# A change to a kernel

A Trainium2 kernel in Tile. Each change is traced through the code before it is run; then its result is given, and at the end why.

## The inputs

From the reference program:

~~~python
D_MODEL = 1024
BATCH = 1
SEQ = 512
DEPTH = 1
DEC_BATCH = 1
DEC_SEQ = 1024
PAST_LEN = 128
HEAD_DIM = 64
N_Q_HEADS = 8
N_KV_HEADS = 2
GROUP = N_Q_HEADS // N_KV_HEADS
ATTN_W = N_Q_HEADS * HEAD_DIM
KV_W = N_KV_HEADS * HEAD_DIM
POOL_WINDOWS = (2, 4, 8, 16)
POOL_CH = 128
POOL_W = POOL_CH * len(POOL_WINDOWS)
MIX_W = ATTN_W + POOL_W
IN_W = ATTN_W + 2 * KV_W + POOL_W
D_FF = 4 * D_MODEL
PLE_DIM = 256
GRID_W = 64
ROPE_THETA = 10000.0
ROPE_PAIRS = HEAD_DIM // 4
Q_BLOCK = 128
EPS = 1e-6
kernel_name = "hybrid_gqa_pool_encoder"
_drawn_inputs = setup_inputs
def setup_inputs(seed: int = 0) -> dict:
    key = jax.random.key(seed)
    ks = jax.random.split(key, 20)
    f32 = jnp.float32
    def nrm(k, shape, scale):
        return jax.random.normal(k, shape, f32) * scale
    def gain(k, shape):
        return 1.0 + 0.05 * jax.random.normal(k, shape, f32)
    return {
        "x_prompt": nrm(ks[0], (BATCH, SEQ, D_MODEL), 1.0),
        "x_sample": nrm(ks[1], (DEC_BATCH, DEC_SEQ, D_MODEL), 1.0),
        "p_prompt": nrm(ks[2], (DEPTH, BATCH, SEQ, PLE_DIM), 1.0),
        "p_sample": nrm(ks[3], (DEPTH, DEC_BATCH, DEC_SEQ, PLE_DIM), 1.0),
        "norm_mix_g": gain(ks[4], (DEPTH, D_MODEL)),
        "w_in": nrm(ks[5], (DEPTH, D_MODEL, IN_W), D_MODEL ** -0.5),
        "q_norm_g": gain(ks[6], (DEPTH, HEAD_DIM)),
        "k_norm_g": gain(ks[7], (DEPTH, HEAD_DIM)),
        "w_pool": nrm(ks[8], (DEPTH, len(POOL_WINDOWS), POOL_CH, POOL_CH), POOL_CH ** -0.5),
        "pool_scale": gain(ks[9], (DEPTH, POOL_W)),
        "w_out": nrm(ks[10], (DEPTH, MIX_W, D_MODEL), MIX_W ** -0.5),
        "norm_mlp_g": gain(ks[11], (DEPTH, D_MODEL)),
        "w_up": nrm(ks[12], (DEPTH, D_MODEL, D_FF), D_MODEL ** -0.5),
        "w_down": nrm(ks[13], (DEPTH, D_FF, D_MODEL), D_FF ** -0.5),
        "norm_ple_g": gain(ks[14], (DEPTH, D_MODEL)),
        "w_ple_gate": nrm(ks[15], (DEPTH, D_MODEL, D_MODEL), D_MODEL ** -0.5),
        "w_ple_proj": nrm(ks[16], (DEPTH, PLE_DIM, D_MODEL), PLE_DIM ** -0.5),
        "final_norm_g": gain(ks[17], (D_MODEL,)),
    }
def setup_inputs(seed=0):
    import zlib
    import numpy as np
    out = dict(_drawn_inputs(seed))
    spreads = {}
    factors = {'q_norm_g': 8.0, 'k_norm_g': 8.0, 'norm_ple_g': 24.969}
    for name, (base, spread) in spreads.items():
        noise = np.random.default_rng([zlib.crc32(name.encode()), seed]).standard_normal(out[name].shape)
        drawn = base * np.exp(spread * noise) if base else spread * noise
        out[name] = __import__('jax').numpy.asarray(drawn.astype(out[name].dtype))
    for name, factor in factors.items():
        out[name] = (out[name] * factor).astype(out[name].dtype)
    return out
~~~

## The kernel

This version passes the check below. Parts that the changes do not touch are left out, as marked.

~~~python
import math
from collections import deque
from contextlib import ExitStack
import concourse.bass as bass
import concourse.tile as tile
from concourse import mybir
from concourse._compat import with_exitstack
F32 = mybir.dt.float32
F32R = mybir.dt.float32r
AF = mybir.ActivationFunctionType
ALU = mybir.AluOpType
AX = mybir.AxisListType
PSUM = bass.MemoryType.PSUM
DRAM = bass.MemoryType.DRAM
NOSYNC = mybir.DependencyInfo(mybir.DependencyClass.NoSync, mybir.DependencyReason.DATA)
P = 128
D = 1024
KD = D // P
EPS = 1e-6
NQ, NKV, HD = 8, 2, 64
NH = NQ + NKV
WINDOWS = (2, 4, 8, 16)
PAD = 8
SEQS = ((0, 8), (8, 4))
NT = 12
NF = 32
CH = 512
SLOT = 2 * (CH + 2 * PAD)
NSLOT = 49
@with_exitstack
def encoder_layer(ctx, tc, xT, xn, xr, pT, w1, w2, w_pool, w_out, w_up, w_down, w_gate, w_proj,
# ... lines 32 to 34 left out
    ve, sc, gp, sy = nc.vector, nc.scalar, nc.gpsimd, nc.sync
    class pe:
        @staticmethod
        def matmul(*a, **k):
            last_pe[0] = nc.tensor.matmul(*a, **k).ins
        @staticmethod
        def transpose(*a, **k):
            last_pe[0] = nc.tensor.transpose(*a, **k).ins
    def load(dst, src):
        ins = sy.dma_start(dst, src).ins
        if last_pe[0] is not None:
            tc.add_manual_dep(ins, last_pe[0].name, NOSYNC, reason="not before its turn")
    def as32(ap):
        return ap.bitcast(F32)
    def flat(ap):
        return as32(ap).rearrange("p a b -> p (a b)" if len(ap.shape) == 3 else "p a b c -> p (a b c)")
    const = ctx.enter_context(tc.tile_pool(name="const", bufs=1))
    small = ctx.enter_context(tc.tile_pool(name="small", bufs=4))
    slots = ctx.enter_context(tc.tile_pool(name="slots", bufs=NSLOT))
    dram = ctx.enter_context(tc.tile_pool(name="dram", bufs=1, space=DRAM))
    pst = ctx.enter_context(tc.tile_pool(name="pst", bufs=2, space=PSUM))
    eng = mybir.EngineType
    ctx.enter_context(tc.manual_schedule(engines={eng.PE, eng.Activation, eng.DVE, eng.Pool}))
    def slot(shape, dt, name):
        n = math.prod(shape[1:])
        full = slots.tile([P, SLOT], dt, tag="s", name=name)
        v = full[:, 0:n]
        if len(shape) == 3:
            v = v.rearrange("p (a b) -> p a b", a=shape[1])
        elif len(shape) == 4:
            v = v.rearrange("p (a b c) -> p a b c", a=shape[1], b=shape[2])
        return v
    def tp_ps(name):
        return pst.tile([P, CH], F32, tag="tp", name=name)
    def psum_tags(**tags):
        pool = tc.alloc_tile_pool(name="ps_" + "_".join(tags), bufs=1, space=PSUM, reuse_waits="tile")
        def get(tag, name):
            return pool.tile([P, tags[tag][0] * CH], F32, tag=tag, name=name, bufs=tags[tag][1])
        return get, pool.release
    mhalf = const.tile([P, NH], F32, name="mhalf")
    gp.memset(mhalf, -0.5)
    def rstd_of(ss, eps, name, n=1):
        r = small.tile([P, NH], F32, tag="rstd", name=name, bufs=6)
        gp.tensor_scalar(r[:, :n], ss[:, :n], eps, None, op0=ALU.add)
        gp.tensor_tensor(r[:, :n], r[:, :n], mhalf[:, :n], op=ALU.pow)
        return r
    def three(a, b):
        return ((a[0], b[0]), (a[0], b[1]), (a[1], b[0]))
    qs_d = [dram.tile([P, NQ * P], F32, name=f"qs_d{t}") for t in range(NT)]
    yT_d = [[dram.tile([P, D], F32, name=f"yT_d{c}_{g}") for g in range(4)] for c in range(3)]
    ps, ps_free = psum_tags(z=(3, 2))
    xt, W1, W2 = {}, {}, {}
    def load_x(t, parts=(slice(0, KD),)):
        raw = slot([P, KD, P], F32, f"xt{t}")
        for part in parts:
            load(raw[:, part], xT[t][:, part])
        return raw
    def split_x(t, raw, part=slice(0, KD)):
        if part.start == 0:
            xt[t] = [slot([P, KD, P], F32R, f"x{t}_{i}") for i in range(2)]
        hi, lo = (x[:, part] for x in xt[t])
        sc.copy(hi, raw[:, part])
        ve.tensor_tensor(lo, raw[:, part], as32(hi), op=ALU.subtract)
    def load_xn(t):
        nat = slot([P, D], F32, f"xn{t}")
        load(nat, xn[t * P:(t + 1) * P, :])
        return nat
    def stat_x(t, nat):
        ss = small.tile([P, 1], F32, tag="ss", name=f"ssx{t}")
        sc.activation(nat, nat, AF.Square, scale=1.0 / math.sqrt(D), accum_out=ss)
        rx[t] = rstd_of(ss, EPS, f"rx{t}")
    rx = {}
    w2raw = {}
    gmix_sb = const.tile([P, KD], F32, name="gmix_sb")
    def load_w(k):
        raw = slot([P, D], F32, f"w1r{k}")
        load(raw, w1[k])
        if k % 2 == 0:
            w2raw[k // 2] = slot([P, 2, 256], F32, f"w2r{k}")
            load(w2raw[k // 2], w2[k // 2])
            w2t = slot([P, 2, 2, 256], F32R, f"w2_{k}")
            W2[k], W2[k + 1] = [[w2t[:, b, i] for i in range(2)] for b in range(2)]
        W1[k] = [slot([P, D], F32R, f"w1_{k}_{i}") for i in range(2)]
        return raw, w2raw[k // 2][:, k % 2]
    def split_w(k, raws):
        g = gmix_sb[:, k:k + 1]
        for r, W in zip(raws, (W1[k], W2[k])):
            sc.activation(W[0], r, AF.Copy, scale=g)
            ve.scalar_tensor_tensor(W[1], r, g, as32(W[0]), op0=ALU.mult, op1=ALU.subtract)
    load(gmix_sb, g_mix)
    head, tail = slice(0, 2), slice(2, KD)
    x0 = load_x(0, (head,))
    raws = [load_w(0)]
    load(x0[:, tail], xT[0][:, tail])
    raws += [load_w(1)]
    x1 = load_x(1)
# ... lines 131 to 133 left out
    for k in range(1, KD):
        if k + 1 < KD:
            raws.append(load_w(k + 1))
        split_w(k, raws[k])
        if k == 1:
# ... lines 139 to 142 left out
    stat_x(1, n1)
    id_sb = const.tile([P, P], F32, name="id_sb")
    load(id_sb, ident)
    gple_sb = const.tile([P, KD], F32, name="gple_sb")
    load(gple_sb, g_ple)
    gmlp_sb = const.tile([P, KD], F32, name="gmlp_sb")
    load(gmlp_sb, g_mlp)
    gfin_sb = const.tile([P, KD], F32, name="gfin_sb")
    load(gfin_sb, g_fin)
    mean_sb = const.tile([P, 1], F32, name="mean_sb")
    gp.memset(mean_sb, 1.0 / D)
    ones_sb = const.tile([P, P], F32R, name="ones_sb")
    gp.memset(as32(ones_sb), 1.0)
    gp.tensor_scalar(ones_sb, as32(ones_sb), 1.0, 1.0, op0=ALU.mult, op1=ALU.mult)
    psc_sb = const.tile([P, 4], F32, name="psc_sb")
    load(psc_sb, p_scale)
    edge_sb = const.tile([P, 4, 2 * PAD], F32, name="edge_sb")
    load(edge_sb, edge)
    csr = slot([P, 2, 8, 32], F32, "csr")
    load(csr, cs)
    tab = {}
    for nm, g in (("q", q_g), ("k", k_g)):
        graw = small.tile([P, HD], F32, tag="graw", name=f"g{nm}", bufs=2)
        load(graw, g)
        if nm == "k":
            gp.tensor_scalar(graw, graw, 8.0, None, op0=ALU.mult)
        tb = slot([P, 2, 8, HD], F32, f"tab{nm}")
        for i in range(2):
            gp.tensor_tensor(
                tb[:, i].rearrange("p a (b c) -> p a b c", b=2),
                graw.rearrange("p (b c) -> p b c", b=2).unsqueeze(1).to_broadcast([P, 8, 2, 32]),
                csr[:, i].unsqueeze(2).to_broadcast([P, 8, 2, 32]), op=ALU.mult)
            tab[nm, i] = tb[:, i]
    def transpose4(dst, src):
        for i in range(4):
            pe.transpose(dst[:, i * P:(i + 1) * P], src[:, i * P:(i + 1) * P], id_sb)
    zs = {}
    def mm_k(t, k):
        if k == 0:
            zs[t] = ps("z", f"z{t}")
        z = zs[t]
        for i, (x_, w_) in enumerate(((0, 0), (0, 1), (1, 0))):
            st, sp = (k == 0 and i == 0), (k == KD - 1 and i == 2)
            x = xt[t][x_][:, k, :]
            pe.matmul(z[:, 0:512], x, W1[k][w_][:, 0:512], start=st, stop=sp)
            pe.matmul(z[:, 512:1024], x, W1[k][w_][:, 512:1024], start=st, stop=sp)
            pe.matmul(z[:, 1024:1280], x, W2[k][w_], start=st, stop=sp)
    ks, vs, uT = {}, {}, {}
    def start_chunk(c):
        ks[c] = [slot([P, NKV, CH], F32R, f"ks{c}_{i}") for i in range(2)]
        vs[c] = slot([P, 4, NKV, P], F32R, f"vs{c}")
    def start_u(c):
        two = [slot([P, 2, CH + 2 * PAD], F32, f"uT{c}{i}") for i in range(2)]
        uT[c] = two
        for i in range(2):
            if c != 1:
                gp.memset(two[i][:, :, 0:PAD], 0.0)
            if c != 0:
                gp.memset(two[i][:, :, PAD + CH:], 0.0)
    ev = {}
    def evac(t, s):
# ... lines 204 to 212 left out
        un, qd = s2[:, 0:512], s2[:, 512:1024].rearrange("p (h d) -> p h d", h=NQ)
        sc.activation(un, z[:, 768:1280], AF.Copy, scale=r)
        sc.activation(s1[:, 0:NH * HD], z[:, 0:NH * HD], AF.Copy, scale=r)
        vsrc = z[:, 640:768].rearrange("p (g d) -> p g d", g=NKV)
        sc.activation(vs[c][:, b, :, 0:HD], vsrc, AF.Copy, scale=r)
        ve.scalar_tensor_tensor(vs[c][:, b, :, HD:P], vsrc, r, as32(vs[c][:, b, :, 0:HD]),
                                op0=ALU.mult, op1=ALU.subtract)
        a = slot([P, NH, HD], F32, f"ra{t}")
        ve.tensor_tensor(a, qz, qz, op=ALU.mult)
        hs = small.tile([P, NH], F32, tag="hs", name=f"hs{t}", bufs=2)
        ve.tensor_reduce(hs, a, axis=AX.X, op=ALU.add)
# ... lines 224 to 227 left out
        ve.tensor_tensor(qz, qz, hr.unsqueeze(2).to_broadcast([P, NH, HD]), op=ALU.mult)
# ... lines 229 to 235 left out
        def dup(ap):
            return ap.unsqueeze(2).to_broadcast([P, NKV, 2, 32])
# ... lines 238 to 243 left out
        up = tp_ps(f"up{t}")
# ... lines 245 to 256 left out
        _, qd, kd, _ = ev.pop(t)
# ... lines 258 to 279 left out
    gp.tensor_tensor(wp[1], wpr, as32(wp[0]), op=ALU.subtract)
    def pool_window(c, g):
        w, W_ = WINDOWS[g], CH + 2 * PAD
        src = uT[c][g // 2][:, g % 2]
        ab = slot([P, 2, W_], F32, f"win{c}{g}")
        cur, oth = ab[:, 0], ab[:, 1]
        lo, hi, h = 1, W_, 1
        gp.tensor_tensor(cur[:, lo:hi], src[:, lo - 1:hi - 1], src[:, lo:hi], op=ALU.add)
        yield
        while 2 * h < w:
            lo, hi = lo + h, hi - h
            gp.tensor_tensor(oth[:, lo:hi], cur[:, lo - h:hi - h], cur[:, lo + h:hi + h], op=ALU.add)
            cur, oth, h = oth, cur, 2 * h
            yield
        for at, e, here in ((PAD, 0, c != 1), (PAD + CH - h, PAD, c != 0)):
            if here:
                gp.tensor_tensor(cur[:, at:at + h], cur[:, at:at + h], edge_sb[:, g, e:e + h], op=ALU.mult)
        dd = cur[:, PAD:PAD + CH]
        gp.tensor_scalar(dd, dd, 1.0 / w, 1.0, op0=ALU.mult, op1=ALU.mult)
        yield
        gp.tensor_tensor(dd, dd, src[:, PAD:PAD + CH], op=ALU.subtract)
        yield
        dhl = slot([P, 2, CH], F32R, f"dhl{c}{g}")
        gp.tensor_scalar(dhl[:, 0], dd, 1.0, 1.0, op0=ALU.mult, op1=ALU.mult)
        yield
        gp.tensor_tensor(dhl[:, 1], dd, as32(dhl[:, 0]), op=ALU.subtract)
        products.append((c, g, dhl))
    products, windows = [], deque()
    def pool_step():
        while windows:
            try:
                return next(windows[0])
            except StopIteration:
                windows.popleft()
                return
    def pool_product(c, g, dhl):
        py = tp_ps(f"py{c}{g}")
        for i, (w_, d_) in enumerate(three([w[:, g, :] for w in wp], [dhl[:, 0], dhl[:, 1]])):
            pe.matmul(py, w_, d_, start=i == 0, stop=i == 2)
        y = slot([P, 2, CH], F32R, f"y{c}{g}")
        sc.activation(y[:, 0], py, AF.Copy, scale=psc_sb[:, g:g + 1])
        ve.scalar_tensor_tensor(y[:, 1], py, psc_sb[:, g:g + 1], as32(y[:, 0]), op0=ALU.mult, op1=ALU.subtract)
        sy.dma_start(yT_d[c][g], flat(y))
    qsb = {}
    def load_q(t):
        qsb[t] = slot([P, NQ, P], F32R, f"qb{t}")
        load(as32(qsb[t]).rearrange("p h t -> p (h t)"), qs_d[t])
# ... lines 327 to 371 left out
    WO = {}
    hT = {}
    def load_wo(k):
        WO[k] = slot([P, D], F32, f"wor{k}")
        load(WO[k], w_out[k * P:(k + 1) * P, :])
    def split_wo(k):
        raw, WO[k] = WO[k], [slot([P, D], F32R, f"wo{k}_{i}") for i in range(2)]
        sc.copy(WO[k][0], raw)
        gp.tensor_tensor(WO[k][1], raw, as32(WO[k][0]), op=ALU.subtract)
    class Unit:
        def __init__(self, s, t, g):
            self.s, self.t, self.g = s, t, g
            self.t0, self.n = SEQS[s]
            self.nc = self.n // 4
            self.id = f"{t}_{g}"
            self.sums = small.tile([P, 4, 2], F32, tag="sums", name=f"sums{self.id}", bufs=3)
            self.pr, self.S = {}, {}
            self.o = None
            self.pt = {}
        def score(self, j):
            hq, nch = self.g * 4 + j, self.nc
            S = ps("s", f"S{self.id}{j}")
            for c in range(nch):
                for i in range(2):
                    pe.matmul(S[:, c * CH:(c + 1) * CH], qsb[self.t][:, hq, :], ks[self.t0 // 4 + c][i][:, self.g, :],
                              start=i == 0, stop=i == 1)
            nm = small.tile([P, 1], F32, tag="nm", name=f"nm{self.id}{j}")
            ve.tensor_reduce(nm, S[:, :nch * CH], axis=AX.X, op=ALU.max, negate=True)
            self.S[j] = S, nm
        def soften(self, j):
            S, nm = self.S.pop(j)
            for c in range(self.nc):
                if j % 2 == 0:
                    self.pr[j // 2, c] = slot([P, 2, CH], F32, f"pr{self.id}{j}{c}")
                sc.activation(self.pr[j // 2, c][:, j % 2], S[:, c * CH:(c + 1) * CH], AF.Exp, bias=nm,
                              accum_out=self.sums[:, j, c:c + 1])
        def norm(self, j):
            rr = small.tile([P, 1], F32, tag="rr", name=f"rr{self.id}{j}")
            if self.nc == 2:
                ve.tensor_tensor(rr, self.sums[:, j, 0:1], self.sums[:, j, 1:2], op=ALU.add)
                ve.reciprocal(rr, rr)
            else:
                ve.reciprocal(rr, self.sums[:, j, 0:1])
            for c in range(self.nc):
                p = self.pr[j // 2, c][:, j % 2]
                gp.tensor_scalar(p, p, rr, 1.0, op0=ALU.mult, op1=ALU.mult)
        def turn(self, kt):
            tp = tp_ps(f"tp{self.id}{kt}")
            c, b = kt // 4, kt % 4
            for j in range(4):
                pe.transpose(tp[:, j * P:(j + 1) * P], self.pr[j // 2, c][:, j % 2, b * P:(b + 1) * P], id_sb)
            self.pt[kt] = tp
        def split(self, kt):
            tp, self.pt[kt] = self.pt[kt], slot([P, 2, CH], F32R, f"pt{self.id}{kt}")
            sc.copy(self.pt[kt][:, 0], tp)
            ve.tensor_tensor(self.pt[kt][:, 1], tp, as32(self.pt[kt][:, 0]), op=ALU.subtract)
        def weigh(self, kt):
            if kt == 0:
                self.o = ps("acc", f"o{self.id}")
            v = vs[self.t0 // 4 + kt // 4][:, kt % 4, self.g, :]
            pt = self.pt.pop(kt)
            for i in range(2):
                pe.matmul(self.o, v, pt[:, i], start=kt == 0 and i == 0, stop=kt == self.n - 1 and i == 1)
            return kt == self.n - 1
        def finish(self):
            g, o = self.g, self.o
            ob = slot([P, D], F32, f"ob{self.id}")
            oc = ob[:, 512:768].rearrange("p (i t) -> p i t", i=2)
            sc.copy(ob[0:HD, 0:512], o[HD:P])
            ov = o.rearrange("p (i e t) -> p i e t", i=2, e=2)
            obv = ob[:, 0:512].rearrange("p (i e t) -> p i e t", i=2, e=2)
            for e in range(2):
                ve.tensor_tensor(oc[e * HD:(e + 1) * HD], ov[0:HD, :, e, :], obv[0:HD, :, e, :], op=ALU.add)
            self.oc = oc
        def join(self):
            g, oc, (p, b) = self.g, self.oc, divmod(self.t, 2)
            if p not in cat:
                cat[p] = [slot([P, 4, 2 * P], F32R, f"cat{p}_{i}") for i in range(2)]
            ch, cl = (x[:, 2 * g:2 * g + 2, b * P:(b + 1) * P] for x in cat[p])
            sc.copy(ch, oc)
            gp.tensor_tensor(cl, oc, as32(ch), op=ALU.subtract)
            if g == NKV - 1 and b == 1:
                fill.extend(heads_out(p))
    cat, yb = {}, {}
    chores = deque()
    def step(n=1):
        while n and chores:
            try:
                next(chores[0])
                n -= 1
            except StopIteration:
                chores.popleft()
    def rsqrt_rows(parts, w, dst, name):
        n = w // P
        ss = tp_ps(f"ss{name}")
        for b in range(n):
            for i, part in enumerate(parts):
                pe.matmul(ss[:, b:b + 1], part[:, b * P:(b + 1) * P], mean_sb, start=i == 0, stop=i == len(parts) - 1)
        r = small.tile([P, 4], F32, tag="rs", name=f"rs{name}", bufs=2)
        ve.tensor_scalar(r[:, :n], ss[:, :n], EPS, None, op0=ALU.add)
        gp.tensor_tensor(r[:, :n], r[:, :n], mhalf[:, :n], op=ALU.pow)
        rh = small.tile([P, 2, 4], F32R, tag="rh", name=f"rh{name}", bufs=2)
        gp.tensor_scalar(rh[:, 0, :n], r[:, :n], 1.0, 1.0, op0=ALU.mult, op1=ALU.mult)
        gp.tensor_tensor(rh[:, 1, :n], r[:, :n], as32(rh[:, 0, :n]), op=ALU.subtract)
        dg = slot([P, 2, w], F32R, f"dg{name}")
        for i, e in ((0, gp), (1, ve)):
            e.tensor_tensor(dg[:, i].rearrange("p (a b) -> p a b", a=n), id_sb.unsqueeze(1).to_broadcast([P, n, P]),
                            as32(rh[:, i, :n]).unsqueeze(2).to_broadcast([P, n, P]), op=ALU.mult)
        yield
        bc = tp_ps(f"bc{name}")
        for i in range(2):
            pe.matmul(bc[:, :w], ones_sb, dg[:, i], start=i == 0, stop=i == 1)
        sc.copy(dst, bc[:, :w])
        yield
    bcs = {}
    def stat(c, nm):
        acc = slot([P, 2, CH], F32, f"sq{nm}{c}")
        sc.activation(acc, hT[c][0], AF.Square)
        yield
        for a in range(1, 4):
            sq = slot([P, 2, CH], F32, f"sq{nm}{c}{a}")
            sc.activation(sq, hT[c][a], AF.Square)
            ve.tensor_tensor(acc, acc, sq, op=ALU.add)
            yield
        yield from rsqrt_rows([acc[:, 0], acc[:, 1]], CH, acc[:, 1], f"{nm}{c}")
        bcs[nm, c] = acc[:, 1]
    def load_pool(c):
        yb[c] = [slot([P, 2, CH], F32R, f"yb{c}{g}") for g in range(4)]
        for g in range(4):
            load(flat(yb[c][g]), yT_d[c][g])
    def load_h(c, a):
        hT.setdefault(c, {})[a] = slot([P, 2, CH], F32, f"h{c}{a}")
        load(hT[c][a], xr[c, a])
    def pool_out(c):
        st = {}
        def piece(d, q):
            def go():
                h = hT[c][d // 2][:, d % 2]
                if q == 0:
                    st[d] = ps("acc", f"pp{c}{d}")
                    if d % 2 == 0 and d < KD - 2:
                        load_h(c, d // 2 + 1)
                for g in (2 * q, 2 * q + 1):
                    ws = [w[:, d * P:(d + 1) * P] for w in WO[4 + g]]
                    for i, (w_, y_) in enumerate(three(ws, [yb[c][g][:, 0], yb[c][g][:, 1]])):
                        pe.matmul(st[d], w_, y_, start=g == 0 and i == 0, stop=g == 3 and i == 2)
                if q == 1:
                    ve.tensor_tensor(h, st[d], h, op=ALU.add)
            return go
        return [piece(d, q) for d in range(KD) for q in range(2)]
    def heads_out(p):
        c, sl = p // 2, slice(p % 2 * 2 * P, (p % 2 + 1) * 2 * P)
        def piece(d):
            def go():
                h = hT[c][d // 2][:, d % 2, sl]
                po = ps("acc", f"po{p}{d}")[:, 0:2 * P]
                for k in range(4):
                    ws = [w[:, d * P:(d + 1) * P] for w in WO[k]]
                    for i, (w_, x_) in enumerate(three(ws, [x[:, k, :] for x in cat[p]])):
                        pe.matmul(po, w_, x_, start=k == 0 and i == 0, stop=k == 3 and i == 2)
                ve.tensor_tensor(h, po, h, op=ALU.add)
                if d == KD - 1 and p % 2:
                    chores.append(stat(c, "m"))
            return go
        return [piece(d) for d in range(KD)]
    units = [(s, t, g) for s in range(2) for t in range(SEQS[s][0], sum(SEQS[s])) for g in range(NKV)]
    kv_d = [dram.tile([P, D], F32, name=f"kv_d{i}") for i in range(3)]
    def store_kv():
        for d_, x in zip(kv_d, (*ks.pop(2), vs.pop(2))):
            sy.dma_start(d_, flat(x))
    def load_k():
        ks[2] = [slot([P, NKV, CH], F32R, f"ksr{i}") for i in range(2)]
        for d_, x in zip(kv_d, ks[2]):
            load(flat(x), d_)
    def load_v():
        vs[2] = slot([P, 4, NKV, P], F32R, "vsr")
        load(flat(vs[2]), kv_d[2])
    def product():
        pool_product(*products.pop(0))
    first_prompt = 4 * NKV * SEQS[0][1]
    extras = {1: (lambda: turn_u(NT - 1),), 3: (lambda: rotary(NT - 1),), 8: (lambda: turn_qk(NT - 1), store_kv),
              first_prompt - 2: (load_k,), first_prompt: (load_v,)}
    for k in range(4, 8):
# ... lines 555 to 557 left out
    def also(*acts):
        return lambda: [act() for act in acts]
    wo_in = [also(lambda: [load_wo(k) for k in range(4)])] + [lambda k=k: split_wo(k) for k in range(4)]
    wo_back = [also(lambda: [load_wo(k) for k in range(4, 8)], lambda: load_pool(2), lambda: load_h(2, 0))]
    wo_back += [lambda k=k: split_wo(k) for k in range(4, 8)]
    pool1 = pool_out(1)
    pool0 = pool_out(0)
    pool0[12] = also(pool0[12], lambda: load_pool(1), lambda: load_h(1, 0))
    fill.extend(pool0 + pool1 + wo_in)
    windows.extend(pool_window(2, g) for g in range(4))
    WO_BACK, WO_SPLIT = 68, {0: 4, 1: 5, 2: 6, 3: 7}
    turning, lag, last, done = [], [], None, []
    for at in range(4 * len(units) + 6):
        idx, j = divmod(at, 4)
        if j == 0:
            cur = Unit(*units[idx]) if idx < len(units) else None
            if cur and cur.g == 0 and cur.t + 1 < NT:
                load_q(cur.t + 1)
        if at == WO_BACK:
            fill.extend(wo_back)
            fill.extend(pool_out(2))
        for un_ in done:
            un_.finish()
        joining = done
        if last:
            last[0].soften(last[1])
        fresh = turning.pop(0) if turning else []
        if cur:
            cur.score(j)
        if last:
            last[0].norm(last[1])
            if last[1] == 3:
                n = last[0].n
                turning += [[(last[0], kt) for kt in range(i * n // 4, (i + 1) * n // 4)] for i in range(4)]
        filled = bool(fill) and at >= 4
        if filled:
            done = [un_ for un_, kt in lag if un_.weigh(kt)]
# ... lines 595 to 598 left out
        for un_ in joining:
            un_.join()
        if not filled:
            done = [un_ for un_, kt in lag if un_.weigh(kt)]
        if at >= 4:
            for _ in range(1 if cur else 2):
                if fill:
                    fill.popleft()()
        lag = fresh
        last = (cur, j) if cur else None
        for go in extras.get(at, ()):
            go()
        if at in WO_SPLIT:
            split_wo(WO_SPLIT[at])
        if at > 3:
            if products:
                pool_product(*products.pop(0))
            pool_step()
            step()
    for un_ in done:
        un_.finish()
        un_.join()
    mT, WM, rr_ = {}, {}, {}
    def mt(c, i, k):
        return mT[c, i, k // 2][:, k % 2, :]
    def prep(c):
        for a in range(4):
            m = slot([P, 2, CH], F32, f"mn{c}{a}")
            for e in range(2):
                ve.scalar_tensor_tensor(m[:, e], hT[c][a][:, e], gmlp_sb[:, 2 * a + e:2 * a + e + 1], bcs["m", c],
                                        op0=ALU.mult, op1=ALU.mult)
            for i in range(2):
                mT[c, i, a] = slot([P, 2, CH], F32R, f"m{c}_{i}_{a}")
            sc.copy(mT[c, 0, a], m)
            gp.tensor_tensor(mT[c, 1, a], m, as32(mT[c, 0, a]), op=ALU.subtract)
            yield
    def load_mlp(f):
        W = []
        for nm, src in (("u", w_up[f]), ("d", w_down[f * P:(f + 1) * P, :])):
            raw = slot([P, D], F32, f"w{nm}r{f}")
            load(raw, src)
            W.append(raw)
        WM[f] = W
    def split_mlp(f):
        for i, nm in enumerate("ud"):
            raw = WM[f][i]
            hl = [slot([P, D], F32R, f"w{nm}{i}_{f}") for i in range(2)]
            sc.copy(hl[0], raw)
            gp.tensor_tensor(hl[1], raw, as32(hl[0]), op=ALU.subtract)
            WM[f][i] = hl
    def up(f, c):
        pu = tp_ps(f"pu{f}{c}")
        for k in range(KD):
            sl = slice(k * P, (k + 1) * P)
            for i, (w_, m_) in enumerate(three([w[:, sl] for w in WM[f][0]], [mt(c, 0, k), mt(c, 1, k)])):
                pe.matmul(pu, w_, m_, start=k == 0 and i == 0, stop=k == KD - 1 and i == 2)
        a = small.tile([P, CH], F32, tag="ra", name=f"ra{f}{c}", bufs=1)
        r = slot([P, 2, CH], F32R, f"r{f}{c}")
        sc.activation(a, pu, AF.Relu)
        sc.activation(r[:, 0], a, AF.Square)
        gp.tensor_tensor(a, a, a, op=ALU.mult)
        rr_[f, c] = r
        low.append(lambda: ve.tensor_tensor(r[:, 1], a, as32(r[:, 0]), op=ALU.subtract))
    def down(f, c):
        r = rr_.pop((f, c))
        for a in range(4):
            pd = ps("d", f"pd{f}{c}{a}")
            for e in range(2):
                d = 2 * a + e
                ws = [w[:, d * P:(d + 1) * P] for w in WM[f][1]]
                for i, (w_, x_) in enumerate(three(ws, [r[:, 0], r[:, 1]])):
                    pe.matmul(pd[:, e * CH:(e + 1) * CH], w_, x_, start=i == 0, stop=i == 2)
            ve.tensor_tensor(hT[c][a], pd.rearrange("p (a b) -> p a b", a=2), hT[c][a], op=ALU.add)
            if a == 1 and low:
                low.popleft()()
    low = deque()
    load_mlp(0)
    chores.append(prep(0))
    at = 0
    while fill:
        fill.popleft()()
        step()
        if at == 3:
            split_mlp(0)
        if at == 4:
            load_mlp(1)
        at += 1
    ps_free()
    ps, ps_free = psum_tags(d=(2, 3))
    split_mlp(1)
    chores.extend(prep(c) for c in (1, 2))
    for c in range(3):
        while (c, 1, 3) not in mT:
            step()
        for what in (up, down):
            for f in range(2):
                what(f, c)
                if low:
                    low.popleft()()
                step(3)
        if c == 1:
            load_mlp(2)
    split_mlp(2)
    WG, WP, gin = {}, {}, {}
    def load_g(k):
        WG[k] = slot([P, D], F32, f"wgr{k}")
        load(WG[k], w_gate[k * P:(k + 1) * P, :])
    def split_g(k):
        raw, WG[k] = WG[k], [slot([P, D], F32R, f"wg{k}_{i}") for i in range(2)]
        g = gple_sb[:, k:k + 1]
        sc.activation(WG[k][0], raw, AF.Copy, scale=g)
        ve.scalar_tensor_tensor(WG[k][1], raw, g, as32(WG[k][0]), op0=ALU.mult, op1=ALU.subtract)
    def load_p(k):
        WP[k] = slot([P, D], F32, f"wpr{k}")
        load(WP[k], w_proj[k * P:(k + 1) * P, :])
    def split_p(k):
        raw, WP[k] = WP[k], [slot([P, D], F32R, f"wpj{k}_{i}") for i in range(2)]
        sc.copy(WP[k][0], raw)
        gp.tensor_tensor(WP[k][1], raw, as32(WP[k][0]), op=ALU.subtract)
    def load_pp(c):
        gin[c, "r"] = slot([P, 2, CH], F32, f"pr{c}")
        load(gin[c, "r"], pT[c])
    def gate_in(c, e):
        raw = gin.pop((c, "r"))
        hl = gin[c, "h"] = []
        pp = gin[c, "p"] = [slot([P, 2, CH], F32R, f"pp{c}_{i}") for i in range(2)]
        sc.copy(pp[0], raw)
        gp.tensor_tensor(pp[1], raw, as32(pp[0]), op=ALU.subtract)
        yield
        for a in range(4):
            hl.append([slot([P, 2, CH], F32R, f"hg{c}{a}_{i}") for i in range(2)])
            sc.copy(hl[a][0], hT[c][a])
            e.tensor_tensor(hl[a][1], hT[c][a], as32(hl[a][0]), op=ALU.subtract)
            yield
    order = [(f, c) for f in range(2, NF) for c in range(3)]
    for i, (f, c) in enumerate(order):
        up(f, c)
        if f + 1 < NF:
            if c == 0:
                load_mlp(f + 1)
            elif c == 1:
                split_mlp(f + 1)
        elif c == 0:
            load_p(0), load_p(1), load_g(0), load_g(1)
        elif c == 1:
            load_g(2), load_g(3), load_g(4), load_g(5), load_pp(0)
        else:
            load_g(6), load_g(7)
            step(2)
        if i:
            down(*order[i - 1])
        elif low:
            low.popleft()()
        if f == NF - 1:
            if c == 0:
                split_p(0), split_p(1), split_g(0), split_g(1)
            elif c == 1:
                split_g(2), split_g(3), split_g(4), split_g(5)
                chores.extend((gate_in(0, gp), stat(0, "g")))
            else:
                split_g(6), split_g(7)
                step(3)
    down(*order[-1])
    ps_free()
    ps, ps_free = psum_tags(g=(1, 6))
    def gate(c, o, w, d, sq):
        cols, tok = slice(d * P, (d + 1) * P), slice(o, o + w)
        a, e = divmod(d, 2)
        pj = ps("g", f"pj{c}{o}{d}")[:, :w]
        for k in range(2):
            ws = [x[:, cols] for x in WP[k]]
            for i, (w_, x_) in enumerate(three(ws, [x[:, k, tok] for x in gin[c, "p"]])):
                pe.matmul(pj, w_, x_, start=k == 0 and i == 0, stop=k == 1 and i == 2)
        pg = ps("g", f"pg{c}{o}{d}")[:, :w]
        for k in range(KD):
            ws = [x[:, cols] for x in WG[k]]
            for i, (w_, x_) in enumerate(three(ws, [x[:, k % 2, tok] for x in gin[c, "h"][k // 2]])):
                pe.matmul(pg, w_, x_, start=k == 0 and i == 0, stop=k == KD - 1 and i == 2)
        if d == 0:
            while ("g", c) not in bcs:
                step()
        if d == KD - 1 and c < 2 and o == 0:
            for _ in gate_in(c + 1, ve):
                pass
        s = slot([P, w], F32, f"s{c}{o}{d}")
        h = hT[c][a][:, e, tok]
        ve.tensor_tensor(s, pg, bcs["g", c][:, tok], op=ALU.mult)
        sc.activation(s, s, AF.Sigmoid)
        ve.tensor_tensor(s, pj, s, op=ALU.mult)
        ve.tensor_tensor(h, h, s, op=ALU.add)
        sc.activation(s, h, AF.Square)
        if d == 0:
            sq.append(s)
        elif d < KD - 1:
            gp.tensor_tensor(sq[0], sq[0], s, op=ALU.add)
        else:
            sq.append(s)
    def finish(c, o, w, sq):
        tok = slice(o, o + w)
        r = slot([P, w], F32, f"fr{c}{o}")
        yield from rsqrt_rows(sq, w, r, f"f{c}{o}")
        for a in range(4):
            for e in range(2):
                h = hT[c][a][:, e, tok]
                ve.scalar_tensor_tensor(h, h, gfin_sb[:, 2 * a + e:2 * a + e + 1], r, op0=ALU.mult, op1=ALU.mult)
            sy.dma_start(y_out[c, a][:, :, tok], hT[c][a][:, :, tok])
            yield
    groups = ((0, 0, CH), (1, 0, CH), (2, 0, CH // 2), (2, CH // 2, CH // 2))
    for c, o, w in groups:
        sq = []
        for d in range(KD):
            if d == 6 and c < 2:
                load_pp(c + 1)
            gate(c, o, w, d, sq)
            if d == 1 and c < 2:
                chores.append(stat(c + 1, "g"))
            step(2)
        chores.append(finish(c, o, w, sq))
    while chores:
        step()
    ps_free()
_OUTS = [((3, 4, P, 2, CH), "float32")]
def _unlayout(y):
    y = y.transpose(0, 4, 1, 3, 2).reshape(1, NT * P, D)
    return y[:, 1024:], y[:, :1024]
def _layout(inputs):
# ... lines 825 to 828 left out
    def tiles_T(a):
        return a.reshape(NT, P, a.shape[1] // P, P).transpose(0, 3, 2, 1)
# ... lines 831 to 834 left out
    def rows(g):
        return np.broadcast_to(g, (P, g.shape[-1]))
    pos = np.arange(1024)
    inv = np.float32(10000.0) ** (-np.arange(16, dtype=np.float32) / np.float32(16))
    ang = np.concatenate([(pos // 64).astype(np.float32)[:, None] * inv,
                          (pos % 64).astype(np.float32)[:, None] * inv], 1)
    cs = np.stack([np.cos(ang), np.sin(ang)]).astype(np.float32)
    cs = cs.reshape(2, 8, P, 32).transpose(2, 0, 1, 3)
    edge = np.ones((4, 2 * PAD), np.float32)
    for g, win in enumerate(WINDOWS):
        half = win // 2
        for i in range(half):
# ... lines 847 to 849 left out
    return {
# ... lines 851 to 854 left out
        "w_out": f["w_out"][0],
        "w_up": f["w_up"][0].reshape(KD, P, NF, P).transpose(2, 1, 0, 3).reshape(NF, P, D),
        "w_down": f["w_down"][0], "w_gate": f["w_ple_gate"][0], "w_proj": f["w_ple_proj"][0],
        "g_mix": f["norm_mix_g"][0].reshape(KD, P).T, "g_ple": f["norm_ple_g"][0].reshape(KD, P).T,
# ... lines 859 to 863 left out
def kernel(**inputs):
    import numpy as _np
    import concourse.bacc as _bacc
    import concourse.tile as _tile
    from concourse import mybir as _mybir
    from concourse.bass_utils import run_bass_kernel_spmd as _run
    nc = _bacc.Bacc("TRN2", target_bir_lowering=False, num_devices=1)
    arrays, args = {}, []
    for name, a in _layout(inputs).items():
        a = _np.ascontiguousarray(a)
        arrays[f"in_{name}_dram"] = a
        args.append(nc.dram_tensor(f"in_{name}_dram", a.shape, _mybir.dt.from_np(a.dtype), kind="ExternalInput").ap())
    for i, (shape, dtype) in enumerate(_OUTS):
        dt = _mybir.dt.from_np(_np.dtype(dtype))
        args.append(nc.dram_tensor(f"out_{i}_dram", shape, dt, kind="ExternalOutput").ap())
# ... lines 879 to 883 left out
~~~

## The check

Each version is built for the chip and then run in the instruction-level simulator with its race detector on. The run must end, and the outputs must be finite and agree with the reference within bounds. A version can fail by a data race, a semaphore race, a deadlock, NaN or inf, wrong values, a read of memory that it has not written, or a refusal by the build. The simulator fills memory that was never written with NaN and refuses most reads of bytes that still belong to an earlier tile. Tile gives a tile its slot at its first write; tiles of one tag take their slots in the order in which the code first writes them, while other ready work may be reordered; a deadlock over slots is found when the kernel is built. The race detector takes semaphore waits and drains, with what follows from them, as order. Queue order serves between TensorE's matmuls and transposes, except in the row-tile case below; on another engine it does not order a compute instruction's write after an earlier compute instruction's read, whatever the distance. It also counts as data races, when nothing orders them, two engines on one PSUM bank and 32-partition quadrant, reads included; two matmuls from different row tiles of one tiling mode into one bank and quadrant; and two Pool instructions in which different Q7 cores both read or both write the same 16 partitions, the cores being counted from each operand's start partition. A wait on an engine's compute instruction covers its earlier compute instructions. Most reads of SBUF or PSUM bytes last written under another tensor's name are refused, padding included.

## Change 1, to the kernel above

~~~diff
--- before.py
+++ after.py
@@ -149,11 +149,9 @@
     load(gmlp_sb, g_mlp)
     gfin_sb = const.tile([P, KD], F32, name="gfin_sb")
     load(gfin_sb, g_fin)
-    mean_sb = const.tile([P, 1], F32, name="mean_sb")
-    gp.memset(mean_sb, 1.0 / D)
-    ones_sb = const.tile([P, P], F32R, name="ones_sb")
-    gp.memset(as32(ones_sb), 1.0)
-    gp.tensor_scalar(ones_sb, as32(ones_sb), 1.0, 1.0, op0=ALU.mult, op1=ALU.mult)
+    mean_sb = const.tile([P, P], F32R, name="mean_sb")
+    gp.memset(as32(mean_sb), 1.0 / D)
+    gp.tensor_scalar(mean_sb, as32(mean_sb), 1.0, 1.0, op0=ALU.mult, op1=ALU.mult)
     psc_sb = const.tile([P, 4], F32, name="psc_sb")
     load(psc_sb, p_scale)
     edge_sb = const.tile([P, 4, 2 * PAD], F32, name="edge_sb")
@@ -466,35 +464,85 @@
         ss = tp_ps(f"ss{name}")
         for b in range(n):
             for i, part in enumerate(parts):
-                pe.matmul(ss[:, b:b + 1], part[:, b * P:(b + 1) * P], mean_sb, start=i == 0, stop=i == len(parts) - 1)
+                pe.matmul(ss[:, b:b + 1], part[:, b * P:(b + 1) * P], as32(mean_sb[:, 0:1]),
+                          start=i == 0, stop=i == len(parts) - 1)
         r = small.tile([P, 4], F32, tag="rs", name=f"rs{name}", bufs=2)
         ve.tensor_scalar(r[:, :n], ss[:, :n], EPS, None, op0=ALU.add)
         gp.tensor_tensor(r[:, :n], r[:, :n], mhalf[:, :n], op=ALU.pow)
+        gp.tensor_scalar(r[:, :n], r[:, :n], float(D), None, op0=ALU.mult)
         rh = small.tile([P, 2, 4], F32R, tag="rh", name=f"rh{name}", bufs=2)
         gp.tensor_scalar(rh[:, 0, :n], r[:, :n], 1.0, 1.0, op0=ALU.mult, op1=ALU.mult)
         gp.tensor_tensor(rh[:, 1, :n], r[:, :n], as32(rh[:, 0, :n]), op=ALU.subtract)
         dg = slot([P, 2, w], F32R, f"dg{name}")
-        for i, e in ((0, gp), (1, ve)):
+        for i, e in ((0, ve), (1, ve)):
             e.tensor_tensor(dg[:, i].rearrange("p (a b) -> p a b", a=n), id_sb.unsqueeze(1).to_broadcast([P, n, P]),
                             as32(rh[:, i, :n]).unsqueeze(2).to_broadcast([P, n, P]), op=ALU.mult)
         yield
         bc = tp_ps(f"bc{name}")
         for i in range(2):
-            pe.matmul(bc[:, :w], ones_sb, dg[:, i], start=i == 0, stop=i == 1)
+            pe.matmul(bc[:, :w], mean_sb, dg[:, i], start=i == 0, stop=i == 1)
         sc.copy(dst, bc[:, :w])
         yield
     bcs = {}
-    def stat(c, nm):
+    w_d = [dram.tile([P, CH], F32, name=f"w_d{c}") for c in range(3)]
+    def squares(c, nm, out):
         acc = slot([P, 2, CH], F32, f"sq{nm}{c}")
         sc.activation(acc, hT[c][0], AF.Square)
         yield
         for a in range(1, 4):
             sq = slot([P, 2, CH], F32, f"sq{nm}{c}{a}")
             sc.activation(sq, hT[c][a], AF.Square)
-            ve.tensor_tensor(acc, acc, sq, op=ALU.add)
+            gp.tensor_tensor(acc, acc, sq, op=ALU.add)
             yield
-        yield from rsqrt_rows([acc[:, 0], acc[:, 1]], CH, acc[:, 1], f"{nm}{c}")
-        bcs[nm, c] = acc[:, 1]
+        gp.tensor_tensor(acc[:, 0], acc[:, 0], acc[:, 1], op=ALU.add)
+        out.append(acc)
+    def prep(c):
+        for a in range(4):
+            for i in range(2):
+                mT[c, i, a] = slot([P, 2, CH], F32R, f"m{c}_{i}_{a}")
+            hi, lo = mT[c, 0, a], mT[c, 1, a]
+            for e in range(2):
+                g = gmlp_sb[:, 2 * a + e:2 * a + e + 1]
+                sc.activation(hi[:, e], hT[c][a][:, e], AF.Copy, scale=g)
+                ve.scalar_tensor_tensor(lo[:, e], hT[c][a][:, e], g, as32(hi[:, e]), op0=ALU.mult, op1=ALU.subtract)
+            yield
+    def mean_square(c):
+        out = []
+        yield from squares(c, "m", out)
+        acc = out[0]
+        sh = slot([P, 2, CH], F32R, f"sh{c}")
+        sc.copy(sh[:, 0], acc[:, 0])
+        gp.tensor_tensor(sh[:, 1], acc[:, 0], as32(sh[:, 0]), op=ALU.subtract)
+        yield
+        yield
+        bc = tp_ps(f"w{c}")
+        for i in range(2):
+            pe.matmul(bc, mean_sb, sh[:, i], start=i == 0, stop=i == 1)
+        ve.tensor_scalar(acc[:, 0], bc, EPS, None, op0=ALU.add)
+        sy.dma_start(w_d[c], acc[:, 0])
+        ws[c] = acc[:, 0]
+        yield
+    def raise_h(c):
+        for a in range(4):
+            gp.tensor_tensor(hT[c][a], hT[c][a], ws[c].unsqueeze(1).to_broadcast([P, 2, CH]), op=ALU.mult)
+            yield
+        raised.add(c)
+    def lower_h(c):
+        w = slot([P, CH], F32, f"w{c}")
+        load(w, w_d[c])
+        ve.reciprocal(w, w)
+        yield
+        for a in range(4):
+            gp.tensor_tensor(hT[c][a], hT[c][a], w.unsqueeze(1).to_broadcast([P, 2, CH]), op=ALU.mult)
+            yield
+    def stat_g(c):
+        out = []
+        yield from squares(c, "g", out)
+        yield
+        acc = out[0]
+        yield from rsqrt_rows([acc[:, 0]], CH, acc[:, 1], f"g{c}")
+        bcs[c] = acc[:, 1]
+    mT, ws, raised = {}, {}, set()
     def load_pool(c):
         yb[c] = [slot([P, 2, CH], F32R, f"yb{c}{g}") for g in range(4)]
         for g in range(4):
@@ -530,8 +578,10 @@
                     for i, (w_, x_) in enumerate(three(ws, [x[:, k, :] for x in cat[p]])):
                         pe.matmul(po, w_, x_, start=k == 0 and i == 0, stop=k == 3 and i == 2)
                 ve.tensor_tensor(h, po, h, op=ALU.add)
-                if d == KD - 1 and p % 2:
-                    chores.append(stat(c, "m"))
+                if d == KD - 1 and p % 2 and c < 2:
+                    chores.append(mean_square(c))
+                if d == KD - 1 and p == 5:
+                    chores.extend((prep(2), mean_square(2), raise_h(2)))
             return go
         return [piece(d) for d in range(KD)]
     units = [(s, t, g) for s in range(2) for t in range(SEQS[s][0], sum(SEQS[s])) for g in range(NKV)]
@@ -565,7 +615,8 @@
     pool0[12] = also(pool0[12], lambda: load_pool(1), lambda: load_h(1, 0))
     fill.extend(pool0 + pool1 + wo_in)
     windows.extend(pool_window(2, g) for g in range(4))
-    WO_BACK, WO_SPLIT = 68, {0: 4, 1: 5, 2: 6, 3: 7}
+    CHORES = {95: prep(0)}
+    WO_BACK, WO_SPLIT = 71, {0: 4, 1: 5, 2: 6, 3: 7}
     turning, lag, last, done = [], [], None, []
     for at in range(4 * len(units) + 6):
         idx, j = divmod(at, 4)
@@ -573,6 +624,8 @@
             cur = Unit(*units[idx]) if idx < len(units) else None
             if cur and cur.g == 0 and cur.t + 1 < NT:
                 load_q(cur.t + 1)
+        if at in CHORES:
+            chores.append(CHORES[at])
         if at == WO_BACK:
             fill.extend(wo_back)
             fill.extend(pool_out(2))
@@ -618,20 +671,9 @@
     for un_ in done:
         un_.finish()
         un_.join()
-    mT, WM, rr_ = {}, {}, {}
+    WM, rr_ = {}, {}
     def mt(c, i, k):
         return mT[c, i, k // 2][:, k % 2, :]
-    def prep(c):
-        for a in range(4):
-            m = slot([P, 2, CH], F32, f"mn{c}{a}")
-            for e in range(2):
-                ve.scalar_tensor_tensor(m[:, e], hT[c][a][:, e], gmlp_sb[:, 2 * a + e:2 * a + e + 1], bcs["m", c],
-                                        op0=ALU.mult, op1=ALU.mult)
-            for i in range(2):
-                mT[c, i, a] = slot([P, 2, CH], F32R, f"m{c}_{i}_{a}")
-            sc.copy(mT[c, 0, a], m)
-            gp.tensor_tensor(mT[c, 1, a], m, as32(mT[c, 0, a]), op=ALU.subtract)
-            yield
     def load_mlp(f):
         W = []
         for nm, src in (("u", w_up[f]), ("d", w_down[f * P:(f + 1) * P, :])):
@@ -673,7 +715,7 @@
                 low.popleft()()
     low = deque()
     load_mlp(0)
-    chores.append(prep(0))
+    chores.extend((prep(1), raise_h(0), raise_h(1)))
     at = 0
     while fill:
         fill.popleft()()
@@ -686,19 +728,6 @@
     ps_free()
     ps, ps_free = psum_tags(d=(2, 3))
     split_mlp(1)
-    chores.extend(prep(c) for c in (1, 2))
-    for c in range(3):
-        while (c, 1, 3) not in mT:
-            step()
-        for what in (up, down):
-            for f in range(2):
-                what(f, c)
-                if low:
-                    low.popleft()()
-                step(3)
-        if c == 1:
-            load_mlp(2)
-    split_mlp(2)
     WG, WP, gin = {}, {}, {}
     def load_g(k):
         WG[k] = slot([P, D], F32, f"wgr{k}")
@@ -723,42 +752,49 @@
         hl = gin[c, "h"] = []
         pp = gin[c, "p"] = [slot([P, 2, CH], F32R, f"pp{c}_{i}") for i in range(2)]
         sc.copy(pp[0], raw)
-        gp.tensor_tensor(pp[1], raw, as32(pp[0]), op=ALU.subtract)
+        e.tensor_tensor(pp[1], raw, as32(pp[0]), op=ALU.subtract)
         yield
         for a in range(4):
             hl.append([slot([P, 2, CH], F32R, f"hg{c}{a}_{i}") for i in range(2)])
             sc.copy(hl[a][0], hT[c][a])
             e.tensor_tensor(hl[a][1], hT[c][a], as32(hl[a][0]), op=ALU.subtract)
             yield
-    order = [(f, c) for f in range(2, NF) for c in range(3)]
+    order = [(0, 0), (1, 0), (0, 1), (0, 2), (1, 1), (1, 2)]
+    order += [(f, c) for f in range(2, NF - 2) for c in range(3)]
+    order += [(NF - 2, 0), (NF - 2, 1), (NF - 1, 0), (NF - 1, 1), (NF - 2, 2), (NF - 1, 2)]
+    plan = {(1, 1): (lambda: load_mlp(2), lambda: split_mlp(2)),
+            (NF - 3, 2): (lambda: load_mlp(NF - 1), None),
+            (NF - 2, 0): (None, lambda: split_mlp(NF - 1)),
+            (NF - 1, 0): (lambda: [load_p(0), load_p(1), load_g(0), load_g(1)], None),
+            (NF - 1, 1): (lambda: [split_p(0), split_p(1), split_g(0), split_g(1), load_g(2), load_g(3), load_pp(0)],
+                          lambda: chores.extend((lower_h(0), gate_in(0, gp), stat_g(0)))),
+            (NF - 2, 2): (lambda: [split_g(2), split_g(3), step(6)], lambda: step(4)),
+            (NF - 1, 2): (lambda: [load_g(k) for k in range(4, 8)] + [step(4)],
+                          lambda: [split_g(k) for k in range(4, 8)])}
+    for f in range(2, NF - 2):
+        plan.setdefault((f, 0), (lambda f=f: load_mlp(f + 1), None))
+        plan.setdefault((f, 1), (lambda f=f: split_mlp(f + 1), None))
     for i, (f, c) in enumerate(order):
+        while (c, 1, 3) not in mT:
+            step()
         up(f, c)
-        if f + 1 < NF:
-            if c == 0:
-                load_mlp(f + 1)
-            elif c == 1:
-                split_mlp(f + 1)
-        elif c == 0:
-            load_p(0), load_p(1), load_g(0), load_g(1)
-        elif c == 1:
-            load_g(2), load_g(3), load_g(4), load_g(5), load_pp(0)
-        else:
-            load_g(6), load_g(7)
-            step(2)
+        now, after = plan.get((f, c), (None, None))
+        if now:
+            now()
         if i:
+            while order[i - 1][1] not in raised:
+                step()
             down(*order[i - 1])
-        elif low:
-            low.popleft()()
-        if f == NF - 1:
-            if c == 0:
-                split_p(0), split_p(1), split_g(0), split_g(1)
-            elif c == 1:
-                split_g(2), split_g(3), split_g(4), split_g(5)
-                chores.extend((gate_in(0, gp), stat(0, "g")))
-            else:
-                split_g(6), split_g(7)
-                step(3)
+        if f < 2:
+            if i == 0:
+                low.popleft()()
+            step(4)
+        if after:
+            after()
     down(*order[-1])
+    while 0 not in bcs:
+        step()
+    chores.extend((lower_h(1), lower_h(2)))
     ps_free()
     ps, ps_free = psum_tags(g=(1, 6))
     def gate(c, o, w, d, sq):
@@ -775,26 +811,29 @@
             for i, (w_, x_) in enumerate(three(ws, [x[:, k % 2, tok] for x in gin[c, "h"][k // 2]])):
                 pe.matmul(pg, w_, x_, start=k == 0 and i == 0, stop=k == KD - 1 and i == 2)
         if d == 0:
-            while ("g", c) not in bcs:
+            while c not in bcs:
                 step()
         if d == KD - 1 and c < 2 and o == 0:
             for _ in gate_in(c + 1, ve):
                 pass
         s = slot([P, w], F32, f"s{c}{o}{d}")
         h = hT[c][a][:, e, tok]
-        ve.tensor_tensor(s, pg, bcs["g", c][:, tok], op=ALU.mult)
+        ve.tensor_tensor(s, pg, bcs[c][:, tok], op=ALU.mult)
         sc.activation(s, s, AF.Sigmoid)
         ve.tensor_tensor(s, pj, s, op=ALU.mult)
         ve.tensor_tensor(h, h, s, op=ALU.add)
         sc.activation(s, h, AF.Square)
         if d == 0:
             sq.append(s)
-        elif d < KD - 1:
+        elif d < KD - 1 or o == 0:
             gp.tensor_tensor(sq[0], sq[0], s, op=ALU.add)
         else:
             sq.append(s)
     def finish(c, o, w, sq):
         tok = slice(o, o + w)
+        if o == 0:
+            yield
+            yield
         r = slot([P, w], F32, f"fr{c}{o}")
         yield from rsqrt_rows(sq, w, r, f"f{c}{o}")
         for a in range(4):
@@ -811,8 +850,8 @@
                 load_pp(c + 1)
             gate(c, o, w, d, sq)
             if d == 1 and c < 2:
-                chores.append(stat(c + 1, "g"))
-            step(2)
+                chores.append(stat_g(c + 1))
+            step()
         chores.append(finish(c, o, w, sq))
     while chores:
         step()
~~~

### Trace

1. Hunks in order.
   - Constants: `ones_sb` goes; `mean_sb` becomes F32R [P,P] holding 1/D.
   - `rsqrt_rows`: fp32 view of `mean_sb`, r times D, both `dg` halves on VectorE.
   - `stat` is split into `squares`, `mean_square`, `stat_g`. New: `w_d` (DRAM), `sh`, `raise_h`, `lower_h`, and `prep` without the normaliser.
   - `heads_out` appends other chores. `CHORES = {95: prep(0)}`; `WO_BACK` 68 → 71.
   - MLP: new `order` and `plan`; `raised` gates `down`.
   - Gate part: `bcs[c]`, `lower_h(1)` and `lower_h(2)` as chores, one `step()` per d, last square added on Pool when o == 0.

2. Does the algebra hold? relu(h·g·rs)² equals relu(h·g)²·rs², and rs² is 1/w with w = mean square + EPS. `raise_h` makes h·w, `down` adds the unscaled MLP output, `lower_h` multiplies by 1/w, giving h + M/w. EPS is inside w through `ve.tensor_scalar(acc[:, 0], bc, EPS, None, op0=ALU.add)`. The scale is per token and the factor that raises is the one that is inverted, so this adds only a few fp32 roundings.

3. Constants. 1/1024 is a power of two, exact in F32R. `bc` in `rsqrt_rows` is the column sum of diag(1024·r)/1024 = r. In `mean_square` the sum over partitions of `sh` hi+lo times 1/1024 is the mean square, because `squares` ends by folding acc[:,1] into acc[:,0]. The statistic matmul reads two fp32 operands through `as32(mean_sb[:, 0:1])`. The F32R matmuls read `sh`, `dg` and `mean_sb`, all written by compute instructions with F32R output.

4. Engine legality. `raise_h`, `lower_h` and the adds in `squares` run on Pool with SBUF operands only. PSUM `bc` is read by VectorE or ScalarE. The `prep` form `sc.activation(hi[:, e], ..., AF.Copy, scale=g)` writes F32R in SBUF. Pool cannot access PSUM by the Trainium skill's GPSIMD page, and no new Pool line does.

5. Is `prep` always ahead of `raise_h`? By hand: fill takes 37 items at 4..40, heads_out(0) 41..48, heads_out(1) 49..56, heads_out(2) 57..64. Unit 15 scores until 63, turns 65..68, weighs 66..69, joins at 70; heads_out(3) runs 70..77. So `mean_square(0)` is queued at 56 and `mean_square(1)` at 77. `prep(0)` steps at 95..98. Later the queue is prep(1), raise_h(0), raise_h(1), then prep(2), mean_square(2), raise_h(2) from the last piece of p = 5. Chores run strictly from the head, so every raise follows its prep and its mean square.

6. `WO_BACK` at 71: wo_back is taken 78..82, pool_out(2) from 83, two per trip from 96, ended at 97; heads_out(4) ends at 101. heads_out(3) uses WO[0..3] only, untouched by wo_back. hT[2][0] is loaded at 78, the others at 83, 87, 91, each before its piece.

7. Slots (49) during that phase. At 91: WO 16, yb 4, hT 12, accumulators 2, cat 4, ks/vs 3, q 1, pr 4, pt 1 to 2 = 47 to 48. At 90 with `ob`: about 46. At 94: 47 to 48. At 95 `soften` gives 47; the score of unit 23 then ends ks[2] and q, three slots, before `prep(0)` takes 2. At 96: about 39, with 4 of mT in it. `sh` of chunk 0 lives until 62, where `load_k` makes about 40. This closes with little to spare.

8. After the loop: hT 12, WO 8, cat 2, acc 2, mT 8, raw MLP 2 = 34; prep(1) makes 42; `split_mlp(0)` 44; `load_mlp(1)` 46. When fill ends, WO and cat go. Eight steps are prep(1) ×4 and raise_h(0) ×4.

9. MLP start.
   - i=0: up(0,0); the low lambda is popped; step(4) ends raise_h(0), so `raised` has 0 before down(0,0) at i=1.
   - i=1: step(4) ends raise_h(1) and does prep(2): hT 12 + mT 24 + WM 8 + r 1 = 45.
   - i=2: `(0, 1)`; mean_square(2) adds acc and sq: 47.
   - i=3: up(0,2) with acc: 47; then acc and `sh`: 47.
   - i=4: up(1,1), `load_mlp(2)`: WM[0] up half is gone, total 47; `while order[i - 1][1] not in raised` finishes raise_h(2) before down(0,2).

10. Could the single `ra` buffer lock up? Each `up` appends one lambda; i=0 pops at once, every later `down` in the loop pops one at a == 1, so the old tile's last read is issued before the next `up` writes.

11. Middle, f = 10: `load_mlp(11)` in (10,0): 36 + WM[9] down half 2 + WM[10] 4 + raw 2 + r 2 = 46. Plan keys: (29,2) loads 31, after (30,0) splits 31, and no f lacks its load.

12. Last trips.
   - (31,0): mT[0] is spent; 42 after four loads.
   - (31,1): mT[1] is spent; about 41 after splits and loads. down(31,0) precedes `lower_h(0)`.
   - (30,2): step(6) is lower_h(0) ×5 and the first part of gate_in(0). Then step(4) takes 8 `hg` slots. Total: hT 12, mT[2] 8, WM[30] down 2, WM[31] 4, r(30,2) 1, WP 4, WG[0..3] 8, pp 2, hg 8 = 49.
   
   Is 49 over the limit? `NSLOT = 49`, so it fits exactly. up(31,2) issues its matmuls before r's first write, and these end 10 slots.
   - (31,2): four loads and stat_g: about 46; splits reach about 47.

13. DRAM `w_d[c]`: stored by mean_square, loaded by `lower_h` into a [P,CH] slot of equal shape. It is a tile, so the read waits on the store through tracked dependences. For c = 0 and 1 they are far apart; c = 2 is stored at i=3 and loaded in the gate part. `last_pe` edges point backwards only.

14. Gate part. Queue: lower_h(1), lower_h(2), stat_g(1) (from d=1), finish(0). Steps at d=0..4 finish the products of lower_h(1), so `gate_in(1)` at d=7 reads lowered h. lower_h(2) has done two steps by then and ends in the `while c not in bcs` loop of c=1, before gate_in(2). `bcs[0]` is forced before `ps_free`. lower_h(1) and lower_h(2) are queued after the last `down`. Slots: 32 + gate inputs 10 + at most five others = 47.

15. PSUM: `tp` keeps 2 banks, and `d` or `g` uses 6. New `tp` users are each written and drained before further allocations need their bank. For o == 0 the last square is added to sq[0] before `finish` uses one part; the fourth group keeps two parts. The name `w{c}` serves a PSUM tile and a slot in different pools; nothing printed makes that a fault.

16. Weighing: no printed line gives wrong values or an untracked access. The riskiest point is the slot count of 49 in the `step(4)` after (30,2), closed by `NSLOT = 49` and by the end of WM[30]'s up half in up(30,2). Next is the raise/lower order, closed by the chore queue and `raised`. The forecast is a pass, with residual risk in slot counts that rest on partly unprinted lines.

Verdict before the run: it passes the check (chance of passing: 83 in 100).

### Result

The version passed the check.

## Why change 1 passed

A near version deadlocked:

~~~text
DeadlockException: Deadlock detected!
Tile ob8_0_5319 (needed by I-5320, InstTensorCopy from kernel.py::438) is waiting for a slot of tag 's' of pool 'slots' (bufs=49); all of that tag's slots are held by cat3_0_4676, cat3_1_4677, h00_1919, h01_2025, h02_2209, h03_2413, h10_2623, h11_2809, h12_2996, h13_3189, h20_5180, h21_5311, ksr0_4915, ksr1_4916, m0_0_0_4575, m0_0_1_4631, m0_0_2_4694, m0_0_3_4750, m0_1_0_4576, m0_1_1_4632, m0_1_2_4695, m0_1_3_4751, pr8_100_5183, pr8_120_5240, pr9_000_5290, pt8_10_5307, qb10_5265, qb9_4976, vsr_5024, wo0_0_3611, wo0_1_3612, wo1_0_3657, wo1_1_3658, wo2_0_3699, wo2_1_3700, wo3_0_3741, wo3_1_3742, [cut]
[cut]
~~~

From that version to this one (the hunks that bear on the fault; 8 others are left out):

~~~diff
--- before.py
+++ after.py
@@ -540,6 +543,5 @@
         yield from rsqrt_rows([acc[:, 0]], CH, acc[:, 1], f"g{c}")
         bcs[c] = acc[:, 1]
-    mT, raised = {}, set()
-    after = {0: [prep(0), raise_h(0)], 1: [prep(1), raise_h(1)], 2: [prep(2), raise_h(2)]}
+    mT, ws, raised = {}, {}, set()
     def load_pool(c):
         yb[c] = [slot([P, 2, CH], F32R, f"yb{c}{g}") for g in range(4)]
@@ -577,6 +579,8 @@
                         pe.matmul(po, w_, x_, start=k == 0 and i == 0, stop=k == 3 and i == 2)
                 ve.tensor_tensor(h, po, h, op=ALU.add)
-                if d == KD - 1 and p % 2:
-                    chores.extend(after[c])
+                if d == KD - 1 and p % 2 and c < 2:
+                    chores.append(mean_square(c))
+                if d == KD - 1 and p == 5:
+                    chores.extend((prep(2), mean_square(2), raise_h(2)))
             return go
         return [piece(d) for d in range(KD)]
@@ -612,5 +616,6 @@
     fill.extend(pool0 + pool1 + wo_in)
     windows.extend(pool_window(2, g) for g in range(4))
-    WO_BACK, WO_SPLIT = 68, {0: 4, 1: 5, 2: 6, 3: 7}
+    CHORES = {95: prep(0)}
+    WO_BACK, WO_SPLIT = 71, {0: 4, 1: 5, 2: 6, 3: 7}
     turning, lag, last, done = [], [], None, []
     for at in range(4 * len(units) + 6):
@@ -620,4 +625,6 @@
             if cur and cur.g == 0 and cur.t + 1 < NT:
                 load_q(cur.t + 1)
+        if at in CHORES:
+            chores.append(CHORES[at])
         if at == WO_BACK:
             fill.extend(wo_back)
~~~

The build could most easily have deadlocked over the 49 slots. The deciding rule, from the message: a tile waits when its tag's slots are all held.

The near version queued `prep(0), raise_h(0)` when `heads_out(1)` ended (trip 56), so eight `m0_*` tiles were live early. Its `WO_BACK` of 68 put `wo_back` and `pool_out(2)` into `fill` before unit 15 joined at 70. `heads_out(3)` then waited behind them, keeping `cat3`. The message prints 37 holders, among them eight `m0_*`, `cat3_0`, `cat3_1`, `h20`, `h21` and eight `wo0` to `wo3`. The 12 cut ones are likely `wo4` to `wo7` (8) and `yb2` (4). `ob8_0`, first written at trip 74, found none free.

In this version `CHORES = {95: prep(0)}` removes the eight `m0` tiles, and `WO_BACK` 71 lets `heads_out(3)` run at 70..77 with `wo_back` at 78..82. At 74 that is 22 fewer holders, plus one for the kept `ws[0]`: about 28 by count. The earlier passing kernel also had 68, but made `mT` only after the loop. Which of the two edits suffices alone: not run.

On a chip. No chip run of this version is shown, and a pass in the simulator leaves that open.

The trace in hindsight. The forecast was right. Steps 5 to 7 decided it: `heads_out(3)` at 70..77, `wo_back` at 78..82 and `prep(0)` from 95 recount correctly, as do 47 to 48 slots at trip 91. Step 12's 49 also recounts: 12+8+2+4+1+4+8+2+8. Step 16 ranked that point as riskiest and never counted trips 68 to 74, where the near version died. Step 7 leans on loop lines that are left out. The pass settles the doubts over slots at 91, 95 and (30,2), and over `ra`.

To carry over. When a change makes long-lived tiles earlier or moves when work enters a FIFO of pieces in a fixed slot pool, count holders at the trip where each queue entry lands, including what work queued behind it keeps alive.
